# A change to a kernel

A Trainium2 kernel in raw Bass. Each change is traced through the code before it is run; then its result is given, and at the end why.

## The inputs

From the reference program:

~~~python
D_MODEL = 1024
BATCH = 1
SEQ = 512
DEPTH = 1
N_MIXERS = 3
RMS_EPS = 1e-6
RW_HEAD = 64
RW_HEADS = D_MODEL // RW_HEAD
RW_DECAY_LORA = 64
RW_AAA_LORA = 64
RW_GATE_LORA = 128
RW_LNX_EPS = 64e-5
RW_N_MIX = 6
SC_WIDTH = 3
LRU_WIDTH = D_MODEL
LRU_HEADS = 4
LRU_BLOCK = LRU_WIDTH // LRU_HEADS
LRU_CONV = 4
LRU_C = 8.0
N_EXPERTS = 16
EXPERT_FF = 2 * D_MODEL
CAPACITY_FACTOR = 2
N_LAYERS_A = (DEPTH + N_MIXERS - 1) // N_MIXERS
N_LAYERS_B = (DEPTH + N_MIXERS - 2) // N_MIXERS
N_LAYERS_C = DEPTH // N_MIXERS
kernel_name = "hybrid_rwkv7_shortconv_rglru_ecmoe_encoder"
~~~

The reference program's inputs, by name, type and shape:

~~~text
x: float32 [1, 512, 1024]
norm_mix_g: float32 [1, 1024]
norm_ffn_g: float32 [1, 1024]
router_w: float32 [1, 1024, 16]
exp_w_gate: float32 [1, 16, 1024, 2048]
exp_w_up: float32 [1, 16, 1024, 2048]
exp_w_down: float32 [1, 16, 2048, 1024]
final_norm_g: float32 [1024]
rw_mu: float32 [1, 6, 1024]
rw_w_in: float32 [1, 3, 1024, 1024]
rw_w0: float32 [1, 2, 1024]
rw_w1: float32 [1, 2, 1024, 64]
rw_w2: float32 [1, 2, 64, 1024]
rw_a0: float32 [1, 2, 1024]
rw_a1: float32 [1, 2, 1024, 64]
rw_a2: float32 [1, 2, 64, 1024]
rw_g1: float32 [1, 1024, 128]
rw_g2: float32 [1, 128, 1024]
rw_k_k: float32 [1, 1024]
rw_k_a: float32 [1, 1024]
rw_r_k: float32 [1, 16, 64]
rw_lnx_g: float32 [1, 1024]
rw_lnx_b: float32 [1, 1024]
rw_w_out: float32 [1, 1024, 1024]
sc_w_in: float32 [0, 1024, 3072]
sc_conv_w: float32 [0, 3, 1024]
sc_w_out: float32 [0, 1024, 1024]
lru_w_in: float32 [0, 1024, 2048]
lru_conv_w: float32 [0, 4, 1024]
lru_conv_b: float32 [0, 1024]
lru_w_a: float32 [0, 2, 4, 256, 256]
lru_b_a: float32 [0, 2, 1024]
lru_w_x: float32 [0, 2, 4, 256, 256]
lru_b_x: float32 [0, 2, 1024]
lru_lambda: float32 [0, 2, 1024]
lru_w_out: float32 [0, 1024, 1024]
~~~

## The kernel

This version passes the check below. Parts that the changes do not touch are left out, as marked.

~~~python
from contextlib import ExitStack
import numpy as np
import concourse.bass as bass
from concourse import mybir
F32 = mybir.dt.float32
ALU = mybir.AluOpType
ACT = mybir.ActivationFunctionType
AX_X = mybir.AxisListType.X
P = 128
D = 1024
SEQ = 512
TILES = SEQ // P
DC = D // P
HEAD = 64
HEADS = D // HEAD
HALF = 512
LORA = 64
EXPERTS = 16
CAP = 2 * SEQ // EXPERTS
FF = 2048
# ... lines 21 to 23 left out
BASE = 16
LEVELS = 2
GIVEN = 1
# ... lines 27 to 30 left out
C_ID, C_CUM, C_SCORE, C_LEVEL, C_EYE, C_TRI, C_ONES, C_HEAD, C_SEL, C_IOTA, C_END = np.cumsum(
# ... lines 32 to 56 left out
def wait_alone(eng, sem, value, tick):
    eng.wait_ge(sem, value)
    eng.sem_inc(tick, 1)
TILE_ORDER = (TILES - 1, *range(TILES - 1))
# ... lines 61 to 67 left out
def head_norm(dve, keep, t):
    chain, head_stat = keep["chain"], keep["head_stat"]
    y3 = keep["y"][:, TILE_ORDER[t], :].rearrange("p (h v) -> p h v", v=HEAD)
    def spread(i):
        return head_stat[:, i, :].unsqueeze(2).to_broadcast([P, HEADS, HEAD])
# ... lines 73 to 92 left out
def build_trunk(nc, io, out):
    scr = {
        name: nc.dram_tensor(f"scratch_{name}", shape, F32, kind="Internal").ap()
# ... lines 96 to 101 left out
    with ExitStack() as ctx:
        keep = {
            "con": ctx.enter_context(nc.sbuf_tensor("con", [P, C_END], F32)),
            "vec": ctx.enter_context(nc.sbuf_tensor("vec", [P, V_END, DC], F32)),
            "gate_low": ctx.enter_context(nc.sbuf_tensor("gate_low", [P, SEQ], F32)),
            "bonus": ctx.enter_context(nc.sbuf_tensor("bonus", [P, TILES, HEADS], F32)),
            "lent": ctx.enter_context(nc.sbuf_tensor("lent_slot", [P, DC, D], F32)),
            "w_out_load": ctx.enter_context(nc.semaphore("w_out_load")),
            "decays_in": ctx.enter_context(nc.semaphore("decays_in")),
            "sp_tick": ctx.enter_context(nc.semaphore("sp_tick")),
            "g2": ctx.enter_context(nc.sbuf_tensor("g2", [P, D], F32)),
            "g2_load": ctx.enter_context(nc.semaphore("g2_load")),
            "head_stat": ctx.enter_context(nc.sbuf_tensor("head_stat", [P, 4, HEADS], F32)),
            **{name: ctx.enter_context(nc.semaphore(name)) for name in ("centred", "squared", "spread_ready", "head_root", "bonus_step", "bonus_done", "lnx_load")},
            "chain": Chain(nc.vector, ctx.enter_context(nc.semaphore("dve_chain"))),
        }
        with nc.sbuf_tensor("y", [P, TILES, D], F32) as y:
# ... lines 119 to 121 left out
            with ExitStack() as moe:
                for name, shape in (("res", [P, TILES, D]), ("slot", [P, TILES, EXPERTS]), ("aff", [P, TILES, EXPERTS])):
                    keep[name] = moe.enter_context(nc.sbuf_tensor(name, shape, F32))
                ring = [moe.enter_context(nc.sbuf_tensor(f"ring{k}", [P, DC, D], F32)) for k in range(RING - 1)]
                keep["ring"] = [*ring[:2], keep["lent"], ring[2]]
                keep["landed"] = [[moe.enter_context(nc.semaphore(f"weights_landed{k}_{half}")) for half in range(2)] for k in range(RING)]
                mix_output(nc, io, scr, keep)
                experts(nc, io, keep, out)
def mix_inputs(nc, io, scr, keep):
    con, vec = keep["con"], keep["vec"]
    ident = con[:, C_ID:C_ID + P]
    with ExitStack() as ctx:
        def sb(name, *shape):
            return ctx.enter_context(nc.sbuf_tensor(name, list(shape), F32))
        def sem(name):
            return ctx.enter_context(nc.semaphore(name))
# ... lines 138 to 151 left out
        stat = sb("stat", P, 3, TILES)
        ps = [ctx.enter_context(nc.psum_tensor(f"mi_ps{i}", [P, HALF], F32)) for i in range(8)]
# ... lines 154 to 174 left out
        def bonus_products(pe, c):
# ... lines 176 to 178 left out
            for t in range(TILES):
                last = pe.matmul(ps[7][:, 4 * t:4 * t + 4], rk[:, P * t:P * t + P], con[:, C_SEL:C_SEL + 4], start=True, stop=True)
# ... lines 181 to 213 left out
        def _(pool):
# ... lines 215 to 230 left out
            for c in range(DC):
                pool.wait_ge(sw_done, c + 1)
                pool.dma_start(scr["sw"][c // TILES, c % TILES], tok[:, c % 2, :]).then_inc(sw_out[c % 2], 16)
                def spill(name, z, src):
                    dst = scr[name] if z is None else scr[name][z]
                    pool.dma_start(dst[:, :, c, :].rearrange("t p s -> p t s"),
                                   src.rearrange("p (t s) -> p t s", s=P)).then_inc(chunk_out, 16)
                if c == DC - 1:
                    pool.wait_ge(proj_mm, 2 * DC - 1)
                    pool.wait_ge(v_scaled, DC)
                    for k in range(DC):
                        pool.tensor_tensor(xm[1][:, k, :], scaled(k), hT[:, k, 1:SEQ + 1], ALU.add).then_inc(v_mixed, 1)
# ... lines 243 to 251 left out
        def _(act):
            for t in range(TILES):
                act.wait_ge(x_load[t], 16)
                act.activation(shift[:, 2 * t:2 * t + 2, :].rearrange("p a b -> p (a b)"), x_in[:, t, :], ACT.Square,
                               accum_out=stat[:, 0, t:t + 1]).then_inc(sq_done, 1)
                act.wait_ge(norm_max, t + 1)
                act.activation(stat[:, 1, t:t + 1], stat[:, 2, t:t + 1], ACT.Sqrt).then_inc(root_done, 1)
            act.wait_ge(low_zero, 1)
            for i, (dst, fn) in enumerate(((tw, ACT.Tanh), (xa, ACT.Copy))):
                act.wait_ge(low_mm, i + 1)
                for z in range(2):
                    rows = slice(LORA * z, LORA * z + LORA)
                    last = act.activation(dst[rows, z, :], ps[i % 2][rows, :], fn)
                last.then_inc(low_ev, 1)
            act.wait_ge(low_mm, 3)
            act.activation(keep["gate_low"][:, :], ps[0][:, :], ACT.Sigmoid).then_inc(low_ev, 1)
            for c in range(DC):
# ... lines 269 to 273 left out
                act.activation(kT[:, :], ps[2][:, :], ACT.Copy).then_inc(kr_ev, 1)
# ... lines 275 to 285 left out
                act.activation(rT[:, :], ps[3][:, :], ACT.Copy).then_inc(kr_ev, 1)
            for k in range(2):
                act.wait_ge(sw_out[k], 16 * TILES)
            for t in range(2):
                act.wait_ge(v_mm, t + 1)
                act.activation(tok[:, t, 0:HALF], ps[t][:, :], ACT.Copy).then_inc(v_ev, 1)
        @block.tensor
        def _(pe):
            pe.wait_ge(ident_load, 32)
            for t in range(TILES):
                pe.wait_ge(h_done, t + 1)
                for g in range(2):
                    for c in range(4):
                        last = pe.transpose(ps[2 * t + g][:, P * c:P * c + P], x_in[:, t, P * (4 * g + c):P * (4 * g + c + 1)], ident)
                    last.then_inc(turned, 1)
            pe.wait_ge(low_load, 16 * 5)
            pe.wait_ge(hT_done, 2 * TILES)
            for i in range(3):
                if i == 2:
                    pe.wait_ge(low_ev, 1)
                for c in range(DC):
                    pe.wait_ge(xm_done, DC * i + c + 1)
                    last = pe.matmul(ps[i % 2][:, :], low_w[:, i, c, :], xm[i % 2][:, c, :], start=c == 0, stop=c == DC - 1)
                last.then_inc(low_mm, 1)
            for c in range(DC):
# ... lines 311 to 321 left out
                for m in range(2):
# ... lines 323 to 325 left out
                    for k in range(DC):
                        if c == 0:
                            pe.wait_ge(xm_done, DC * (3 + m) + k + 1)
                        last = pe.matmul(ps[2 + m][:, :], w_ring[:, q % 2, m, k, P * (c % 2):P * (c % 2) + P],
                                         xm[(3 + m) % 2][:, k, :], start=k == 0, stop=k == DC - 1)
                    last.then_inc(proj_mm, 1)
# ... lines 332 to 345 left out
            for t in range(2):
                for k in range(DC):
                    pe.wait_ge(v_mixed, k + 1)
                    last = pe.matmul(ps[t][:, :], xm[1][:, k, P * t:P * t + P], w_v[:, k, :], start=k == 0, stop=k == DC - 1)
                last.then_inc(v_mm, 1)
            bonus_products(pe, DC - 1)
        @block.vector
        def _(dve):
# ... lines 354 to 356 left out
            for z in range(2):
                other = slice(LORA * (1 - z), LORA * (1 - z) + LORA)
                dve.memset(tw[other, z, :], 0.0)
                last = dve.memset(xa[other, z, :], 0.0)
            last.then_inc(low_zero, 1)
            for t in range(TILES):
                dve.wait_ge(sq_done, t + 1)
                dve.tensor_scalar(stat[:, 2, t:t + 1], stat[:, 0, t:t + 1], 1.0 / D, EPS, ALU.mult, ALU.add).then_inc(norm_max, 1)
                dve.wait_ge(root_done, t + 1)
                chain.link(dve.reciprocal(stat[:, 1, t:t + 1], stat[:, 1, t:t + 1]))
                dve.tensor_scalar(x_in[:, t, :], x_in[:, t, :], stat[:, 1, t:t + 1], None, ALU.mult).then_inc(h_done, 1)
            dve.wait_ge(ident_load, 32)
            for t in range(TILES):
                for g in range(2):
                    dve.wait_ge(turned, 2 * t + g + 1)
                    dve.tensor_tensor(hT[:, 4 * g:4 * g + 4, 1 + P * t:1 + P * t + P], ps[2 * t + g][:, :].rearrange("p (c s) -> p c s", s=P),
                                      vec[:, V_NORM, 4 * g:4 * g + 4].unsqueeze(2).to_broadcast([P, 4, P]), ALU.mult).then_inc(hT_done, 1)
            dve.wait_ge(hT_done, 2 * TILES)
            def mix(i, c):
                dve.scalar_tensor_tensor(out=xm[i % 2][:, c, :], in0=shift[:, c, :], scalar=vec[:, V_MU + MIXES[i], c:c + 1],
                                         in1=hT[:, c, 1:SEQ + 1], op0=ALU.mult, op1=ALU.add).then_inc(xm_done, 1)
# ... lines 378 to 388 left out
            for c in range(DC):
                for h in range(2):
# ... lines 391 to 393 left out
                    cols = slice(HALF * h, HALF * h + HALF)
                    dve.tensor_tensor(tok[:, c % 2, cols], ps[h][:, :], w0_row[:, c // TILES, cols], ALU.add).then_inc(sw_sum, 1)
# ... lines 396 to 401 left out
                dve.scalar_tensor_tensor(out=kk[:, :], in0=kT[:, :], scalar=vec[:, V_KK, c:c + 1], in1=rn[:, :],
                                         op0=ALU.mult, op1=ALU.mult).then_inc(kk_done, 1)
                dve.wait_ge(kk_done, c + 1)
                for z in range(2):
# ... lines 406 to 409 left out
                    last = dve.tensor_tensor(bz[:, z, :], kk[:, :], aT[:, z, :], ALU.mult)
                last.then_inc(keys_done, 1)
# ... lines 412 to 415 left out
                dve.scalar_tensor_tensor(out=rk[:, :], in0=rT[:, :], scalar=vec[:, V_RK, c:c + 1], in1=ts[:, :],
                                         op0=ALU.mult, op1=ALU.mult).then_inc(rk_done, 1)
# ... lines 418 to 420 left out
def recurrence(nc, io, scr, keep):
    con, y = keep["con"], keep["y"]
    ident = con[:, C_ID:C_ID + P]
    with ExitStack() as ctx:
        def sb(name, *shape):
            return ctx.enter_context(nc.sbuf_tensor(name, list(shape), F32))
        def sem(name):
            return ctx.enter_context(nc.semaphore(name))
# ... lines 429 to 440 left out
        S = [[sb(f"S{b}{q}", P, DC, HEAD) for q in range(2)] for b in range(2)]
# ... lines 442 to 447 left out
        pI = [ctx.enter_context(nc.psum_tensor(f"pI{i}", [P, HALF], F32)) for i in range(4)]
# ... lines 449 to 476 left out
        def half(n, q):
            return 1 - q if n % 2 else q
        def rows(e):
# ... lines 480 to 488 left out
        def _(sp):
            def load_decays(n):
                sp.dma_start(IN[:, SW_, :], scr["sw"][n % 2, tile(n)]).then_inc(decays_in, 16)
            def load_streams(n):
                t, b = tile(n), n % 2
                for s, src in ((R_, scr["r"][t]), (KK_, scr["kk"][t]), (BZ_, scr["bz"][b, t]), (KD_, scr["kd"][b, t])):
                    sp.dma_start(IN[:, s, :], src.rearrange("p c s -> p (c s)")).then_inc(streams_in, 16)
            def load_v(n):
                for u in range(2):
                    for e in range(2):
                        src = scr["v"][tile(n)][rows(u), :].rearrange("t (c e v) -> t e c v", e=2, v=HEAD)[:, e]
                        sp.dma_start(UV[n % 2][rows(1 - e), e, :, u, :], src).then_inc(v_in[n % 2], 16)
            def blocks(n):
# ... lines 502 to 504 left out
                for e in range(2):
                    sp.dma_start(square("blocks", 0, e),
                                 SC[n % 3][rows(e), e, :, :, 0:HEAD].rearrange("s c u t -> s (c u) t")).then_inc(blocks_out, 16)
# ... lines 508 to 511 left out
            def inverses(n):
# ... lines 513 to 522 left out
                for a, dst in enumerate((XT[n % 2], X)):
                    for e in range(2):
                        sp.dma_start(dst[rows(e), :, :], square("inverses", a, e)).then_inc(base_in, 16)
# ... lines 526 to 532 left out
            for a in range(2):
                for e in range(2):
                    sp.dma_start(square("inverses", a, e), X[rows(e), :, :]).then_inc(zeroed, 16)
# ... lines 536 to 539 left out
            for t in range(2):
                sp.wait_ge(v_ev, t + 1)
                sp.dma_start(scr["v"][t][:, HALF:D], v_stage[t][:, HALF:D]).then_inc(v_out[t], 16)
# ... lines 543 to 569 left out
            sp.dma_start(v_last, scr["v"][TILE_ORDER[0]]).then_inc(v_in[0], 16)
            sp.dma_start(keep["lnx_b"], io["rw_lnx_b"][0].partition_broadcast(P)).then_inc(keep["lnx_load"], 16)
            sp.wait_ge(prep_dve, UNITS)
            sp.dma_start(keep["lnx_g"], io["rw_lnx_g"][0].partition_broadcast(P)).then_inc(keep["lnx_load"], 16)
            sp.dma_start(keep["g2"][:, :], io["rw_g2"][0]).then_inc(keep["g2_load"], 16)
            sp.wait_ge(prep_keys, UNITS)
            sp.wait_ge(y_mm, 2 * LAST)
            sp.dma_start(keep["lent"][:, :, :], io["rw_w_out"][0].rearrange("(c p) e -> p c e", p=P)).then_inc(keep["w_out_load"], 16)
        @block.gpsimd
        def _(pool):
# ... lines 580 to 583 left out
            def base(n):
# ... lines 585 to 595 left out
                for k in range(BASE - 1):
                    r = k if b else BASE - 1 - k
                    on, cols = (slice(r + 1, BASE), slice(0, r + 1)) if b else (slice(0, r), slice(r, BASE))
# ... lines 599 to 610 left out
        def _(act):
            def decays(n):
                b, k = n % 2, n % 4
                first, last = (P, 0) if b else (0, P)
                for u in range(4):
# ... lines 616 to 624 left out
                    act.activation(p_mid[k][:, cs], two[:, :, first], ACT.Exp, scale=DECAY).then_inc(exp_done, 1)
            def turned_keys(n):
                if n:
                    act.wait_ge(s_mm, steps_summed(n - 1))
                for k in range(4):
                    act.wait_ge(tk_mm, 4 * n + k + 1)
                    act.activation(TK[:, 2 * k:2 * k + 2, :, :].rearrange("p c u s -> p (c u s)"), pS[k % 2][:, :], ACT.Copy).then_inc(tk_ev, 1)
            def negated_r(n, q):
                act.wait_ge(r_mm, 2 * n + q + 1)
                act.activation(RN[:, :, :].rearrange("p c v -> p (c v)"), (pT[0], pI[0])[q][:, :], ACT.Copy, scale=-1.0).then_inc(r_ev, 1)
            def removed(n, q):
                act.wait_ge(u_mm, 2 * n + q + 1)
                act.activation(UV[n % 2][rows(0), 0, :, half(n, q), :], pT[1 - q][rows(0), :].rearrange("p (c v) -> p c v", v=HEAD),
                               ACT.Copy).then_inc(u_ev[0], 1)
            def projected(pieces):
                for k in pieces:
# ... lines 641 to 644 left out
                    act.activation(v_stage[t % 2][:, HALF * h:HALF * h + HALF], pT[k % 2][:, :], ACT.Copy).then_inc(v_ev, 1)
# ... lines 646 to 841 left out
        def _(dve):
# ... lines 843 to 856 left out
            def queries(n, k):
# ... lines 858 to 861 left out
                ins = dve.tensor_tensor(QR[n % 3][:, :, :, rows(k)], IN[:, stream, :].rearrange("p (c u s) -> p c u s", u=2, s=HEAD),
                                         decay[:, :, span].rearrange("p c (u s) -> p c u s", s=HEAD), ALU.mult)
                if k:
                    ins.then_inc(prep_dve, 1)
            def masked(n, g):
                if g == 0 and n >= 3:
                    dve.wait_ge(y_mm, 2 * (n - 2))
                for e in range(2):
                    at = C_SCORE + P * (2 * (n % 2) + e)
                    dve.wait_ge(score_mm, 8 * n + 2 * g + e + 1)
                    dve.tensor_tensor(SC[n % 3][:, e, 2 * g:2 * g + 2, :, :].rearrange("p c u s -> p (c u) s"),
                                      pS[e][:, :].rearrange("p (k s) -> p k s", s=P),
                                      con[:, at:at + P].unsqueeze(1).to_broadcast([P, 4, P]), ALU.mult).then_inc(score_ev, 1)
            def cross(n, level, g, bank, count):
                at = C_LEVEL + HEAD * level
                dve.wait_ge(inv_mm, FILLS * n + count)
                dve.tensor_tensor(W[:, DC * g:DC * g + DC, :], pI[bank][:, :].rearrange("p (k s) -> p k s", s=HEAD),
                                  con[:, at:at + HEAD].unsqueeze(1).to_broadcast([P, DC, HEAD]), ALU.mult).then_inc(inv_ev, 1)
            def add_to(n, buffer, g, bank, count):
                into = buffer[:, DC * g:DC * g + DC, :].rearrange("p k s -> p (k s)")
                dve.wait_ge(inv_mm, FILLS * n + count)
                dve.tensor_tensor(into, into, pI[bank][:, :], ALU.add).then_inc(inv_ev, 1)
            def removed(n, q):
                dve.wait_ge(u_mm, 2 * n + q + 1)
                dve.tensor_copy(UV[n % 2][rows(1), 1, :, half(n, q), :], pT[1 - q][rows(1), :].rearrange("p (c v) -> p c v", v=HEAD))\
                   .then_inc(u_ev[1], 1)
            def add_state(n, q):
# ... lines 889 to 896 left out
                dve.tensor_tensor(into, S[b][q][:, :, :].rearrange("p c v -> p (c v)"), pT[q][:, :], ALU.add).then_inc(s_ev, 1)
            def add_y(n, e):
                dve.wait_ge(y_mm, 2 * n + e + 1)
                into = y[:, tile(n), :].rearrange("p (c e v) -> p c e v", e=2, v=HEAD)[:, :, e, :]
                src = pI[2 + e][:, :].rearrange("p (c v) -> p c v", v=HEAD)
                if n < TILES:
                    ins = dve.tensor_copy(into, src)
                else:
                    ins = dve.tensor_tensor(into, into, src, ALU.add)
# ... lines 906 to 917 left out
            for n in range(UNITS):
# ... lines 919 to 950 left out
                    add_state(n, 1)
                    masked(n + 2, 2)
                add_y(n, 0)
                if ahead:
                    masked(n + 2, 3)
                add_y(n, 1)
                if ahead:
                    b = n % 2
                    chain.link(dve.tensor_tensor(step_on[:, :], p_end[n % 4][:, :], p_mid[(n + 2) % 4][:, :], ALU.mult))
                    dve.wait_ge(s_ev, 2 * n + 2)
                    dve.tensor_tensor(S[b][0][:, :, :], carry[b][:, :, :], step_on[:, :].unsqueeze(2).to_broadcast([P, DC, HEAD]),
# ... lines 962 to 980 stand in the diff
def mix_output(nc, io, scr, keep):
    con, y, res, bonus = keep["con"], keep["y"], keep["res"], keep["bonus"]
    ident = con[:, C_ID:C_ID + P]
    with ExitStack() as ctx:
        def sb(name, *shape):
            return ctx.enter_context(nc.sbuf_tensor(name, list(shape), F32))
        def sem(name):
            return ctx.enter_context(nc.semaphore(name))
        w_out = keep["ring"][2]
        lent = keep["ring"][3]
        rows = lent[:, 0:3, :]
        g2, v_in, unread = keep["g2"], lent[:, 4:6, :], lent[:, 7, :]
        keep["squares"], keep["lnx_g"], keep["lnx_b"] = lent[:, 6, :], rows[:, 0, :], rows[:, 1, :]
        w_router = sb("w_router", P, DC, EXPERTS)
        turned_in = sb("turned_in", P, DC, P)
        h2T = sb("h2T", P, DC, P)
        stat = sb("mo_stat", P, 4, TILES)
        prob = sb("prob", P, TILES, EXPERTS)
        soft = sb("soft", P, 3, TILES)
        affT, work = sb("affT", EXPERTS, SEQ), sb("work", EXPERTS, 2, SEQ)
        top8 = sb("top8", EXPERTS, 2, 8)
        mask = sb("mask", P, TILES, EXPERTS)
        ps = [ctx.enter_context(nc.psum_tensor(f"mo_ps{i}", [P, HALF], F32)) for i in range(8)]
        v_load = [sem(f"mo_v_load{k}") for k in range(2)]
        router_load, x_load = sem("router_load"), sem("mo_x_load")
        gate_mm, gated = sem("gate_mm"), sem("gated")
        turn1, turn1_ev, out_mm, added = sem("turn1"), sem("turn1_ev"), sem("out_mm"), sem("added")
        res_squared, res_mean, res_root = sem("res_squared"), sem("res_mean"), sem("res_root")
        h2_done, turn2, turn2_ev, logit_mm = sem("h2_done"), sem("turn2"), sem("turn2_ev"), sem("logit_mm")
        shifted, exped, prob_done = sem("shifted"), sem("exped"), sem("prob_done")
        aff_turn, mask_done, mask_turn, mask_ev, count_mm = (sem(n) for n in ("aff_turn", "mask_done", "mask_turn", "mask_ev", "count_mm"))
        block = ctx.enter_context(nc.Block())
        @block.sync
        def _(sp):
            def load_block(m):
                for half in range(2):
                    load_half_block(sp, io, keep, 0, m, m, half)
            def load_v(t):
                if t >= 3:
                    sp.wait_ge(gated, 2 * (t - 1))
                sp.dma_start(v_in[:, t % 2, :], scr["v"][TILE_ORDER[t]]).then_inc(v_load[t % 2], 16)
            load_v(1)
            for name in ("lnx_g", "lnx_b"):
# ... lines 1024 to 1030 stand in the diff
            load_block(1)
            sp.wait_ge(out_mm, 2 * TILES)
            load_block(2)
            sp.wait_ge(h2_done, TILES)
            load_block(3)
        @block.gpsimd
        def _(pool):
            for t in range(1, TILES):
                pool.wait_ge(v_load[t % 2], 16 * ((t + 1) // 2))
                add_bonus(pool, keep, t, v_in[:, t % 2, :])
        @block.scalar
        def _(act):
            def first(t):
# ... lines 1044 to 1046 left out
                for g in range(2):
                    act.wait_ge(turn1, 2 * t + g + 1)
                    act.activation(turned_in[:, 4 * g:4 * g + 4, :].rearrange("p c s -> p (c s)"), ps[2 + g][:, :], ACT.Copy).then_inc(turn1_ev, 1)
            def second(t):
                act.wait_ge(added, 2 * t + 2)
                act.activation(unread, res[:, TILE_ORDER[t], :], ACT.Square, accum_out=stat[:, 0, t:t + 1]).then_inc(res_squared, 1)
                act.wait_ge(res_mean, t + 1)
                act.activation(stat[:, 2, t:t + 1], stat[:, 1, t:t + 1], ACT.Sqrt).then_inc(res_root, 1)
                if t:
                    act.wait_ge(logit_mm, t)
                for g in range(2):
                    act.wait_ge(turn2, 2 * t + g + 1)
                    act.activation(h2T[:, 4 * g:4 * g + 4, :].rearrange("p c s -> p (c s)"), ps[2 + g][:, :], ACT.Copy).then_inc(turn2_ev, 1)
            first(0)
            for t in range(1, TILES):
                first(t)
# ... lines 1063 to 1068 left out
        def _(pe):
            def gate(t):
                for h in range(2):
                    if t:
                        pe.wait_ge(gated, 2 * (t - 1) + h + 1)
                    pe.matmul(ps[h][:, :], keep["gate_low"][:, P * TILE_ORDER[t]:P * TILE_ORDER[t] + P], g2[:, HALF * h:HALF * h + HALF],
                              start=True, stop=True).then_inc(gate_mm, 1)
            def turn(t, turned):
                for g in range(2):
                    for c in range(4):
                        k = 4 * g + c
                        mm = pe.transpose(ps[2 + g][:, P * c:P * c + P], y[:, TILE_ORDER[t], P * k:P * k + P], ident)
                    mm.then_inc(turned, 1)
            def project(t, h):
                if t:
                    pe.wait_ge(added, 2 * (t - 1) + h + 1)
                for c in range(DC):
                    mm = pe.matmul(ps[4 + h][:, :], turned_in[:, c, :], w_out[:, c, HALF * h:HALF * h + HALF], start=c == 0, stop=c == DC - 1)
                mm.then_inc(out_mm, 1)
            def turn_h2(t):
                pe.wait_ge(h2_done, t + 1)
                turn(t, turn2)
            def logits(t):
                pe.wait_ge(turn2_ev, 2 * t + 2)
                for c in range(DC):
                    mm = pe.matmul(ps[6][:, EXPERTS * TILE_ORDER[t]:EXPERTS * TILE_ORDER[t] + EXPERTS], h2T[:, c, :], w_router[:, c, :], start=c == 0, stop=c == DC - 1)
# ... lines 1095 to 1097 left out
            for t in range(TILES):
# ... lines 1099 to 1101 left out
                turn(t, turn1)
# ... lines 1103 to 1111 left out
                if t:
                    if t == 1:
                        pe.wait_ge(router_load, 16)
# ... lines 1115 to 1118 left out
            for t in range(TILES):
                mm = pe.transpose(ps[7][0:EXPERTS, P * t:P * t + P], keep["aff"][:, t, :], ident)
            mm.then_inc(aff_turn, 1)
            pe.wait_ge(mask_done, 1)
            for t in range(TILES):
                mm = pe.transpose(ps[6][:, EXPERTS * t:EXPERTS * t + EXPERTS], affT[:, P * t:P * t + P], ident[0:EXPERTS, 0:EXPERTS])
            mm.then_inc(mask_turn, 1)
            pe.wait_ge(mask_ev, 1)
            pe.matmul(ps[7][:, 0:TILES * EXPERTS], con[:, C_TRI:C_TRI + P], mask[:, :, :].rearrange("p t e -> p (t e)"), start=True, stop=False)
            for t in range(TILES - 1):
                later = ps[7][:, EXPERTS * (t + 1):EXPERTS * TILES].rearrange("p (t e) -> p t e", e=EXPERTS)
                mm = pe.matmul(later, con[:, C_ONES:C_ONES + P], mask[:, t:t + 1, :].to_broadcast([P, TILES - 1 - t, EXPERTS]),
# ... lines 1131 to 1133 left out
        def _(dve):
            chain = keep["chain"]
            def first(t):
                yt = y[:, TILE_ORDER[t], :]
# ... lines 1138 to 1140 left out
                for h in range(2):
                    cols = slice(HALF * h, HALF * h + HALF)
                    dve.wait_ge(gate_mm, 2 * t + h + 1)
                    dve.tensor_tensor(yt[:, cols], yt[:, cols], ps[h][:, :], ALU.mult).then_inc(gated, 1)
            def second(t):
                rest = res[:, TILE_ORDER[t], :]
                if t == 0:
                    dve.wait_ge(x_load, 16 * 2)
                for h in range(2):
                    cols = slice(HALF * h, HALF * h + HALF)
                    dve.wait_ge(out_mm, 2 * t + h + 1)
                    dve.tensor_tensor(rest[:, cols], rest[:, cols], ps[4 + h][:, :], ALU.add).then_inc(added, 1)
                dve.wait_ge(res_squared, t + 1)
# ... lines 1154 to 1161 stand in the diff
            for t in range(1, TILES):
                first(t)
                second(t - 1)
            second(TILES - 1)
            dve.wait_ge(logit_mm, TILES)
            logits = ps[6][:, 0:TILES * EXPERTS].rearrange("p (t e) -> p t e", e=EXPERTS)
            chain.link(dve.tensor_reduce(soft[:, 0, :], logits, AX_X, ALU.max))
            dve.tensor_tensor(prob[:, :, :], logits, spread_soft(0), ALU.subtract).then_inc(shifted, 1)
            dve.wait_ge(exped, 1)
            chain.link(dve.tensor_reduce(soft[:, 1, :], prob[:, :, :], AX_X, ALU.add))
            chain.link(dve.reciprocal(soft[:, 2, :], soft[:, 1, :]))
            dve.tensor_tensor(keep["aff"][:, :, :], prob[:, :, :], spread_soft(2), ALU.mult).then_inc(prob_done, 1)
            dve.wait_ge(aff_turn, 1)
            chain.link(dve.tensor_copy(work[:, 0, :], ps[7][0:EXPERTS, :]))
# ... lines 1176 to 1180 left out
            dve.tensor_copy(mask[:, :, :].rearrange("p t e -> p (t e)"), ps[6][:, 0:TILES * EXPERTS]).then_inc(mask_ev, 1)
            dve.wait_ge(mask_ev, 1)
            dve.wait_ge(count_mm, 1)
            slot = keep["slot"][:, :, :].rearrange("p t e -> p (t e)")
            chain.link(dve.tensor_tensor(slot, ps[7][:, 0:TILES * EXPERTS], mask[:, :, :].rearrange("p t e -> p (t e)"), ALU.mult))
def experts(nc, io, keep, out):
    con, h2, res, ring, landed = keep["con"], keep["y"], keep["res"], keep["ring"], keep["landed"]
    ident = con[:, C_ID:C_ID + P]
    with ExitStack() as ctx:
        def sb(name, *shape):
            return ctx.enter_context(nc.sbuf_tensor(name, list(shape), F32))
        def sem(name):
# ... lines 1193 to 1206 stand in the diff
        gate_mm, up_mm, silu_done, hid_done = sem("e_gate_mm"), sem("up_mm"), sem("silu_done"), sem("e_hid_done")
        hid_turn, hid_ev = sem("hid_turn"), sem("hid_ev")
        down_mm, down_ev = sem("down_mm"), sem("down_ev")
        scat_mm, scat_add = sem("scat_mm"), sem("scat_add")
        row_load, norm_squared, norm_mean, norm_root, normed, stored = (
            sem(f"final_{n}") for n in ("row_load", "squared", "mean", "root", "normed", "stored"))
        sp_tick = keep["sp_tick"]
        norm_row = hid[:, :, :].rearrange("p j f -> p (j f)")
        unread = xin[:, :, :, :].rearrange("p c e s -> p (c e s)")
        DONE = 2 * TILES * (EXPERTS - 1) + GIVEN
        EARLY = slice(0, TILES - 1)
        norm_stat = sb("norm_stat", P, 4, TILES)
        out_t = out.rearrange("b (t p) d -> (b t) p d", p=P)
        PAIRS = EXPERTS // 2
        PER = 2 * WEIGHT_BLOCKS
        TURNS = PER // RING
        block = ctx.enter_context(nc.Block())
        @block.sync
        def _(sp):
            def body(i, last):
                for m in range(RING, PER if last else PER + RING):
                    slot = m % RING
                    e = 2 * i + m // WEIGHT_BLOCKS
                    before = m - RING
# ... lines 1231 to 1237 stand in the diff
            with sp.Fori(0, PAIRS - 1) as i:
                body(i, False)
            body(PAIRS - 1, True)
            sp.wait_ge(hid_turn, 2 * EXPERTS + GIVEN)
            sp.dma_start(norm_row, io["final_norm_g"].partition_broadcast(P)).then_inc(row_load, 16)
            for t in range(TILES):
                sp.wait_ge(normed, t + 1)
                sp.dma_start(out_t[t], res[:, t, :]).then_inc(stored, 16)
            sp.wait_ge(stored, 16 * TILES)
        @block.tensor
# ... lines 1248 to 1284 stand in the diff
                        for c in range(4):
                            mm = pe.transpose(pX[j][:, P * c:P * c + P], hid[:, j, :].rearrange("p (h f c) -> p h c f", h=2, c=2)[:, c // 2, c % 2, :], ident)
                        mm.then_inc(hid_turn, 1)
                    def down(j):
                        pe.wait_ge(hid_ev, 2 * n + j + 1 + GIVEN)
                        if j == 0:
                            pe.wait_ge(down_ev, 2 * n + GIVEN)
                        for half in range(2):
                            w = half_block(e, 4 + j, half)
                            for c in (2 * half, 2 * half + 1):
                                for h in range(2):
                                    for s in range(2):
# ... lines 1297 to 1354 stand in the diff
                    act.wait_ge(norm_squared, t)
                act.activation(unread, res[:, t, :], ACT.Square, accum_out=norm_stat[:, 0, t:t + 1]).then_inc(norm_squared, 1)
                if t == TILES - 2:
                    act.wait_ge(norm_mean, 1)
                    act.activation(norm_stat[:, 2, EARLY], norm_stat[:, 1, EARLY], ACT.Sqrt).then_inc(norm_root, 1)
            act.wait_ge(norm_mean, 2)
            act.activation(norm_stat[:, 2, TILES - 1:TILES], norm_stat[:, 1, TILES - 1:TILES], ACT.Sqrt).then_inc(norm_root, 1)
        @block.vector
        def _(dve):
# ... lines 1364 to 1375 stand in the diff
                    dve.wait_ge(scat_turn, n + GIVEN)
# ... lines 1377 to 1394 stand in the diff
                dve.wait_ge(norm_root, k + 1)
                keep["chain"].link(dve.reciprocal(norm_stat[:, 3, ts], norm_stat[:, 2, ts]))
                dve.wait_ge(row_load, 16)
                for t in tiles:
                    dve.scalar_tensor_tensor(out=res[:, t, :], in0=res[:, t, :], scalar=norm_stat[:, 3, t:t + 1], in1=norm_row,
                                             op0=ALU.mult, op1=ALU.mult).then_inc(normed, 1)
_INS = ["x", "norm_ffn_g", "router_w", "exp_w_gate", "exp_w_up", "exp_w_down", "final_norm_g", "rw_w_in", "rw_w0", "rw_w1",
        "rw_w2", "rw_a1", "rw_a2", "rw_g1", "rw_g2", "rw_lnx_g", "rw_lnx_b", "rw_w_out"]
def kernel(**inputs):
    import concourse.bacc as bacc
    from concourse.bass_utils import run_bass_kernel_spmd
    nc = bacc.Bacc("TRN2", target_bir_lowering=False, num_devices=1)
    arrays, io = {}, {}
    def give(name, a):
        a = np.ascontiguousarray(a)
        arrays[f"in_{name}"] = a
        io[name] = nc.dram_tensor(f"in_{name}", a.shape, mybir.dt.from_np(a.dtype), kind="ExternalInput").ap()
    for name in _INS:
        give(name, inputs[name])
    rows = np.concatenate([np.asarray(inputs[n]).reshape(-1, D)
                           for n in ("norm_mix_g", "rw_mu", "rw_a0", "rw_k_k", "rw_k_a", "rw_r_k")], axis=0)
    give("vectors", rows.reshape(V_END, DC, P).transpose(2, 0, 1))
    give("consts", constants())
    out = nc.dram_tensor("out", (1, SEQ, D), F32, kind="ExternalOutput").ap()
    build_trunk(nc, io, out)
    r = run_bass_kernel_spmd(nc, [arrays], core_ids=[0])
    return r.results[0]["out"]
~~~

## The check

Each version is built for the chip and then run in the instruction-level simulator with its race detector on. The run must end, and the outputs must be finite and agree with the reference within bounds. A version can fail by a data race, a semaphore race, a deadlock, NaN or inf, wrong values, a read of memory that it has not written, or a refusal by the build. The simulator fills memory that was never written with NaN and refuses most reads of bytes that still belong to an earlier tile.

## Change 1, to the kernel above

~~~diff
--- before.py
+++ after.py
@@ -962,19 +962,17 @@
                                       ALU.mult).then_inc(state_ready, 1)
 WEIGHT_BLOCKS = 6
 RING = 4
-def weight_block(io, expert, m):
-    half = slice(D * (m // 2), D * (m // 2) + D) if m < 4 else slice(D * (m - 4), D * (m - 4) + D)
-    if m < 4:
-        w = io["exp_w_gate" if m % 2 == 0 else "exp_w_up"]
-        return w[0, bass.ds(expert, 1), :, half].rearrange("a (c p) f -> p (a c) f", p=P)
-    return None
+def up_rows(io, expert, m, half):
+    w = io["exp_w_gate" if m < 2 else "exp_w_up"]
+    k = 4 * (m % 2) + 2 * half
+    return w[0, bass.ds(expert, 1), :, :].rearrange("a (p k) f -> p (a k) f", p=P)[:, k:k + 2, :]
 def down_rows(io, expert, j, half):
     rows = io["exp_w_down"][0, bass.ds(expert, 1), D * j:D * j + D, :]
     return rows.rearrange("a (s h p c) d -> p (a s) h (c d)", s=2, h=2, p=P)[:, :, half, :]
 def load_half_block(sp, io, keep, expert, m, slot, half):
     ks = slice(DC // 2 * half, DC // 2 * half + DC // 2)
     if m < 4:
-        src, dst = weight_block(io, expert, m)[:, ks, :], keep["ring"][slot][:, ks, :]
+        src, dst = up_rows(io, expert, m, half), keep["ring"][slot][:, ks, :].rearrange("p (k f) d -> p k (f d)", k=2)
     else:
         src, dst = down_rows(io, expert, m - 4, half), keep["ring"][slot][:, ks, :].rearrange("p (s c) d -> p s (c d)", s=2)
     sp.dma_start(dst, src).then_inc(keep["landed"][slot][half], 16)
@@ -1024,7 +1022,7 @@
                 sp.dma_start(keep[name], io[f"rw_{name}"][0].partition_broadcast(P)).then_inc(keep["lnx_load"], 16)
             sp.dma_start(rows[:, 2, :], io["norm_ffn_g"][0].partition_broadcast(P)).then_inc(x_load, 16)
             sp.dma_start(res[:, :, :], io["x"].rearrange("b (t p) d -> p (b t) d", p=P)).then_inc(x_load, 16)
-            sp.dma_start(w_router[:, :, :], io["router_w"][0].rearrange("(c p) e -> p c e", p=P)).then_inc(router_load, 16)
+            sp.dma_start(w_router[:, :, :], io["router_w"][0].rearrange("(p c) e -> p c e", p=P)).then_inc(router_load, 16)
             load_v(2)
             load_block(0)
             load_v(3)
@@ -1154,8 +1152,9 @@
                 dve.tensor_scalar(stat[:, 1, t:t + 1], stat[:, 0, t:t + 1], 1.0 / D, EPS, ALU.mult, ALU.add).then_inc(res_mean, 1)
                 dve.wait_ge(res_root, t + 1)
                 chain.link(dve.reciprocal(stat[:, 3, t:t + 1], stat[:, 2, t:t + 1]))
-                dve.scalar_tensor_tensor(out=y[:, TILE_ORDER[t], :], in0=rest, scalar=stat[:, 3, t:t + 1], in1=rows[:, 2, :],
-                                         op0=ALU.mult, op1=ALU.mult).then_inc(h2_done, 1)
+                dve.scalar_tensor_tensor(out=y[:, TILE_ORDER[t], :].rearrange("s (k p) -> s p k", p=P),
+                                         in0=rest.rearrange("s (p k) -> s p k", p=P), scalar=stat[:, 3, t:t + 1],
+                                         in1=rows[:, 2, :].rearrange("s (p k) -> s p k", p=P), op0=ALU.mult, op1=ALU.mult).then_inc(h2_done, 1)
             def spread_soft(i):
                 return soft[:, i, :].unsqueeze(2).to_broadcast([P, TILES, EXPERTS])
             first(0)
@@ -1193,14 +1192,13 @@
             return ctx.enter_context(nc.semaphore(name))
         pick = sb("pick", P, TILES, 2, CAP)
         gated_pick = sb("gated_pick", P, TILES, 2, CAP)
-        scatter = sb("scatter", P, SEQ)
+        scatter = sb("scatter", P, 2, SEQ)
         xin = sb("xin", P, DC, 2, CAP)
-        silu = sb("silu", P, HALF)
+        silu = sb("silu", P, 2, HALF)
         hid = sb("hid", P, 2, HALF)
         hidT = sb("hidT", P, 2, 4, P)
         yexp = sb("yexp", P, D)
-        pG, pU = (ctx.enter_context(nc.psum_tensor(n, [P, HALF], F32)) for n in ("pG", "pU"))
-        pD, pX, pO = ([ctx.enter_context(nc.psum_tensor(f"{n}{i}", [P, HALF], F32)) for i in range(2)] for n in ("pD", "pX", "pO"))
+        pG, pU, pD, pX = ([ctx.enter_context(nc.psum_tensor(f"{n}{i}", [P, HALF], F32)) for i in range(2)] for n in ("pG", "pU", "pD", "pX"))
         picked, gate_picked = sem("picked"), sem("gate_picked")
         gath_mm, gath_ev = sem("gath_mm"), sem("gath_ev")
         scat_turn, scat_ev = sem("scat_turn"), sem("scat_ev")
@@ -1231,7 +1229,7 @@
                     n, kind = 2 * i + before // WEIGHT_BLOCKS, before % WEIGHT_BLOCKS
                     for half in range(2):
                         if kind < 4:
-                            wait_alone(sp, (gate_mm, up_mm)[kind % 2], 4 * n + 2 * (kind // 2) + half + 1, sp_tick)
+                            wait_alone(sp, (gate_mm, up_mm)[kind // 2], 4 * n + 2 * (kind % 2) + half + 1, sp_tick)
                         else:
                             wait_alone(sp, down_mm, 4 * n + 2 * (kind - 4) + half + 1, sp_tick)
                         load_half_block(sp, io, keep, e, m % WEIGHT_BLOCKS, slot, half)
@@ -1248,37 +1246,39 @@
         def _(pe):
             for given in (gath_mm, scat_turn, hid_turn):
                 pe.sem_inc(given, GIVEN)
-            def body(i):
+            def gather(i, g):
+                for c in range(4):
+                    k = 4 * g + c
+                    for t in range(TILES):
+                        mm = pe.matmul(pX[g][:, P * c:P * c + P], h2[:, t, P * k:P * k + P],
+                                       pick[:, t].rearrange("p e s -> p (e s)"), start=t == 0, stop=t == TILES - 1)
+                mm.then_inc(gath_mm, 1)
+            def spread(n, e):
+                pe.wait_ge(down_ev, 2 * n + 2 + GIVEN)
+                pe.wait_ge(scat_ev, n + 1 + GIVEN)
+                for u in range(2 * TILES):
+                    t, h = u // 2, u % 2
+                    if u >= 2:
+                        pe.wait_ge(scat_add, 2 * TILES * n + u - 1 + GIVEN)
+                    pe.matmul(pG[h][:, :], scatter[:, e, P * t:P * t + P], yexp[:, HALF * h:HALF * h + HALF], start=True,
+                              stop=True).then_inc(scat_mm, 1)
+            def body(i, first=False, last=False):
                 def half_block(e, m, half):
                     n = WEIGHT_BLOCKS * e + m
                     slot = n % RING
                     pe.wait_ge(landed[slot][half], 16 * (TURNS * i + n // RING + 1))
                     return ring[slot]
-                def gather(g):
-                    pe.wait_ge(gath_ev, 2 * i + GIVEN)
-                    pe.wait_ge(scat_ev, 2 * i + GIVEN)
-                    pe.wait_ge(hid_ev, 4 * i + GIVEN)
-                    for c in range(4):
-                        k = 4 * g + c
-                        for t in range(TILES):
-                            mm = pe.matmul(pX[g][:, P * c:P * c + P], h2[:, t, P * k:P * k + P],
-                                           pick[:, t].rearrange("p e s -> p (e s)"), start=t == 0, stop=t == TILES - 1)
-                    mm.then_inc(gath_mm, 1)
-                pe.wait_ge(picked, i + 1)
-                gather(0)
                 for e in range(2):
                     n = 2 * i + e
-                    def up_down(which, psum, m):
+                    def up_block(which, psum, m):
                         for half in range(2):
-                            w = half_block(e, m, half)
-                            if e == 0 and m == 0:
-                                if half == 1:
-                                    gather(1)
-                                pe.wait_ge(gath_ev, 2 * i + half + 1 + GIVEN)
-                            for k in range(DC // 2 * half, DC // 2 * half + DC // 2):
-                                for s in range(2):
-                                    mm = pe.matmul(psum[HEAD * s:HEAD * s + HEAD, :], xin[:, k, e, :], w[:, k, HALF * s:HALF * s + HALF],
-                                                   start=k == 0, stop=k == DC - 1)
+                            w = half_block(e, m, half)[:, :, :].rearrange("p k d -> p (k d)")
+                            for r in (2 * half, 2 * half + 1):
+                                k = 4 * (m % 2) + r
+                                for f in range(4):
+                                    s = f % 2
+                                    mm = pe.matmul(psum[f // 2][HEAD * s:HEAD * s + HEAD, :], xin[:, k, e, :],
+                                                   w[:, FF * r + HALF * f:FF * r + HALF * f + HALF], start=k == 0, stop=k == DC - 1)
                             mm.then_inc(which, 1)
                     def turn(j):
                         pe.wait_ge(hid_done, 2 * n + j + 1 + GIVEN)
@@ -1297,58 +1297,77 @@
                                         mm = pe.matmul(pD[h][HEAD * s:HEAD * s + HEAD, :], hidT[:, j, c, HEAD * s:HEAD * s + HEAD],
                                                        w[:, 4 * half + 2 * s + c % 2, HALF * h:HALF * h + HALF], start=j == 0 and c == 0, stop=j == 1 and c == 3)
                             mm.then_inc(down_mm, 1)
+                    if first and e == 0:
+                        pe.wait_ge(picked, 1)
+                        for g in range(2):
+                            gather(0, g)
+                    if e == 0:
+                        pe.wait_ge(gath_ev, 2 * i + 2 + GIVEN)
                     pe.wait_ge(silu_done, 2 * n + GIVEN)
-                    up_down(gate_mm, pG, 0)
+                    if not first:
+                        pe.wait_ge(scat_add, 2 * TILES * (n - 1) + GIVEN)
+                    up_block(gate_mm, pG, 0)
                     pe.wait_ge(gate_picked, n + 1 + GIVEN)
+                    pe.wait_ge(hid_ev, 2 * n + GIVEN)
                     for t in range(TILES):
                         mm = pe.transpose(pX[0][:, P * t:P * t + P], gated_pick[:, t].rearrange("p e s -> p (e s)"), ident)
                     mm.then_inc(scat_turn, 1)
+                    up_block(gate_mm, pG, 1)
                     pe.wait_ge(hid_done, 2 * n + GIVEN)
-                    up_down(up_mm, pU, 1)
-                    pe.wait_ge(silu_done, 2 * n + 1 + GIVEN)
-                    up_down(gate_mm, pG, 2)
+                    for m in (2, 3):
+                        up_block(up_mm, pU, m)
+                    pe.wait_ge(silu_done, 2 * n + 2 + GIVEN)
+                    if not (first and e == 0):
+                        spread(n - 1, 1 - e)
                     pe.wait_ge(scat_ev, n + 1 + GIVEN)
-                    turn(0)
-                    up_down(up_mm, pU, 3)
-                    down(0)
-                    turn(1)
-                    down(1)
-                    pe.wait_ge(down_ev, 2 * n + 2 + GIVEN)
-                    for u in range(2 * TILES):
-                        t, h = u // 2, u % 2
-                        if u >= 2:
-                            pe.wait_ge(scat_add, 2 * TILES * n + u - 1 + GIVEN)
-                        else:
-                            pe.wait_ge(scat_add, 2 * TILES * n + GIVEN)
-                        pe.matmul(pO[h][:, :], scatter[:, P * t:P * t + P], yexp[:, HALF * h:HALF * h + HALF], start=True,
-                                  stop=True).then_inc(scat_mm, 1)
-            with pe.Fori(0, PAIRS) as i:
+                    if e == 1 and not last:
+                        pe.wait_ge(picked, i + 2)
+                        for g in range(2):
+                            gather(i + 1, g)
+                    for j in range(2):
+                        if e == 1 and not last:
+                            pe.wait_ge(gath_ev, 2 * i + 2 + j + 1 + GIVEN)
+                        turn(j)
+                    for j in range(2):
+                        down(j)
+            body(0, first=True)
+            with pe.Fori(1, PAIRS - 1) as i:
                 body(i)
+            body(PAIRS - 1, last=True)
+            pe.wait_ge(scat_add, 2 * TILES * (EXPERTS - 1) + GIVEN)
+            spread(EXPERTS - 1, 1)
         @block.scalar
         def _(act):
             for given in (gath_ev, scat_ev, hid_ev, silu_done, down_ev):
                 act.sem_inc(given, GIVEN)
-            def body(i):
+            def gathered(i):
                 for g in range(2):
                     act.wait_ge(gath_mm, 2 * i + g + 1 + GIVEN)
                     act.activation(xin[:, 4 * g:4 * g + 4].rearrange("p c e s -> p (c e s)"), pX[g][:, :], ACT.Copy).then_inc(gath_ev, 1)
+            def body(i, first=False, last=False):
                 for e in range(2):
                     n = 2 * i + e
+                    act.wait_ge(scat_turn, n + 1 + GIVEN)
+                    if not first:
+                        act.wait_ge(scat_mm, 2 * TILES * (n - 1))
+                    act.activation(scatter[:, e, :], pX[0][:, :], ACT.Copy).then_inc(scat_ev, 1)
+                    act.wait_ge(gate_mm, 4 * n + 4)
+                    act.wait_ge(hid_done, 2 * n + GIVEN)
                     for j in range(2):
-                        act.wait_ge(gate_mm, 4 * n + 2 * j + 2)
-                        act.wait_ge(hid_done, 2 * n + j + GIVEN)
-                        act.activation(silu[:, :], pG[:, :], ACT.Silu).then_inc(silu_done, 1)
-                        if j == 0:
-                            act.wait_ge(scat_turn, n + 1 + GIVEN)
-                            act.activation(scatter[:, :], pX[0][:, :], ACT.Copy).then_inc(scat_ev, 1)
+                        act.activation(silu[:, j, :], pG[j][:, :], ACT.Silu).then_inc(silu_done, 1)
+                    if e == 1 and not last:
+                        gathered(i + 1)
                     for j in range(2):
                         act.wait_ge(hid_turn, 2 * n + j + 1 + GIVEN)
                         act.activation(hidT[:, j].rearrange("p c s -> p (c s)"), pX[j][:, :], ACT.Copy).then_inc(hid_ev, 1)
                     act.wait_ge(down_mm, 4 * n + 4)
                     for h in range(2):
                         act.activation(yexp[:, HALF * h:HALF * h + HALF], pD[h][:, :], ACT.Copy).then_inc(down_ev, 1)
-            with act.Fori(0, PAIRS) as i:
+            gathered(0)
+            body(0, first=True)
+            with act.Fori(1, PAIRS - 1) as i:
                 body(i)
+            body(PAIRS - 1, last=True)
             for t in range(TILES):
                 act.wait_ge(scat_add, DONE + 2 * t + 2)
                 if t:
@@ -1364,12 +1383,17 @@
             for given in (hid_done, scat_add, gate_picked):
                 dve.sem_inc(given, GIVEN)
             iota = con[:, C_IOTA:C_IOTA + CAP]
-            def body(i):
-                dve.wait_ge(gath_mm, 2 * i + GIVEN)
-                dve.wait_ge(gate_picked, 2 * i + GIVEN)
+            def choose(i):
                 dve.tensor_tensor(pick[:, :, :, :], iota.unsqueeze(1).unsqueeze(1).to_broadcast([P, TILES, 2, CAP]),
                                   keep["slot"][:, :, bass.ds(2 * i, 2)].unsqueeze(3).to_broadcast([P, TILES, 2, CAP]),
                                   ALU.is_equal).then_inc(picked, 1)
+            def add_spread(n):
+                for u in range(2 * TILES):
+                    t, h = u // 2, u % 2
+                    dve.wait_ge(scat_mm, 2 * TILES * n + u + 1)
+                    cols = res[:, t, HALF * h:HALF * h + HALF]
+                    dve.tensor_tensor(cols, cols, pG[h][:, :], ALU.add).then_inc(scat_add, 1)
+            def body(i, first=False, last=False):
                 dve.wait_ge(picked, i + 1)
                 for e in range(2):
                     n = 2 * i + e
@@ -1377,18 +1401,23 @@
                     dve.tensor_tensor(gated_pick[:, :, :, :], pick[:, :, e:e + 1, :].to_broadcast([P, TILES, 2, CAP]),
                                       keep["aff"][:, :, bass.ds(n, 1)].unsqueeze(3).to_broadcast([P, TILES, 2, CAP]),
                                       ALU.mult).then_inc(gate_picked, 1)
+                    if e == 1 and not last:
+                        dve.wait_ge(gath_mm, 2 * i + 2 + GIVEN)
+                        dve.wait_ge(gate_picked, n + 1 + GIVEN)
+                        choose(i + 1)
+                    dve.wait_ge(silu_done, 2 * n + 2 + GIVEN)
+                    dve.wait_ge(up_mm, 4 * n + 4)
+                    dve.wait_ge(hid_turn, 2 * n + GIVEN)
                     for j in range(2):
-                        dve.wait_ge(silu_done, 2 * n + j + 1 + GIVEN)
-                        dve.wait_ge(up_mm, 4 * n + 2 * j + 2)
-                        dve.wait_ge(hid_turn, 2 * n + GIVEN)
-                        dve.tensor_tensor(hid[:, j, :], silu[:, :], pU[:, :], ALU.mult).then_inc(hid_done, 1)
-                    for u in range(2 * TILES):
-                        t, h = u // 2, u % 2
-                        dve.wait_ge(scat_mm, 2 * TILES * n + u + 1)
-                        cols = res[:, t, HALF * h:HALF * h + HALF]
-                        dve.tensor_tensor(cols, cols, pO[h][:, :], ALU.add).then_inc(scat_add, 1)
-            with dve.Fori(0, PAIRS) as i:
+                        dve.tensor_tensor(hid[:, j, :], silu[:, j, :], pU[j][:, :], ALU.mult).then_inc(hid_done, 1)
+                    if not (first and e == 0):
+                        add_spread(n - 1)
+            choose(0)
+            body(0, first=True)
+            with dve.Fori(1, PAIRS - 1) as i:
                 body(i)
+            body(PAIRS - 1, last=True)
+            add_spread(EXPERTS - 1)
             for k, (ts, tiles) in enumerate(((EARLY, range(TILES - 1)), (slice(TILES - 1, TILES), (TILES - 1,)))):
                 dve.wait_ge(norm_squared, tiles[-1] + 1)
                 dve.tensor_scalar(norm_stat[:, 1, ts], norm_stat[:, 0, ts], 1.0 / D, EPS, ALU.mult, ALU.add).then_inc(norm_mean, 1)
~~~

### Trace

1. Hunks in order.
   - `up_rows` replaces `weight_block`. A gate/up block is now 4 contraction rows by all 2048 columns, with row = 8p + k.
   - `w_router` is loaded as `(p c)`.
   - h2 is written to `y` with its channels permuted.
   - `scatter` and `silu` become doubled. The PSUM list becomes pG, pU, pD and pX, two each, and pO is gone.
   - The SP wait picks `kind // 2` and `kind % 2`.
   - PE: `gather` moves out of the body, `spread` is split out, `up_block` replaces `up_down`, and body 0 and the last body are peeled. Spread of expert n-1 moves into body n, in pG.
   - ACT: `gathered` is split out, both silus run together, and there is a `scat_mm` wait.
   - DVE: `choose` and `add_spread` are split out, with peeling to match.

2. Do the weight bytes match between DMA and matmul? Source: `"a (p k) f -> p (a k) f"` gives [128, 8, 2048], sliced `k:k+2` with k = 4(m%2)+2·half. Destination: four 1024-wide rows seen as [128, 2, 2048]. Shapes agree. In `up_block`, `FF * r + HALF * f` for half 1, r = 2 is column 4096, which is ring row 4, the first row of `ks` for half 1. Its contraction index is 4(m%2)+2, the same k as in the DMA. Bank f//2, partitions 64·(f%2), holds FF columns 512f onward, so bank j holds 1024j + 512s. That is the earlier meaning of `hid[:, j, :]`, so `down` still fits.

3. Is channel 8p+k on partition p everywhere? The h2 write puts input 8p+k at position 128k+p. `turn` and `gather` take columns `P*k:P*k+P`, so partition p carries channel 8p+k. Router weights use `(p c)`, the same mapping. The norm gain in `rows[:, 2, :]` is viewed with `(p k)` like `rest`. `res` itself stays in natural order, as the scatter and the output need. `turn(t, turn1)` reads `y` before h2 overwrites it, and `w_out` keeps its natural layout. Each operand of the new `scalar_tensor_tensor` is [128,128,8], all three in SBUF pages with start partition 0. Legal.

4. Accumulation bits: four groups run interleaved over k, two per bank, on partitions 0-63 and 64-127. The Trainium skill's PSUM page puts the cleared zero region at bank × quadrants written, so `start` of s = 1 leaves s = 0 alone. The gated-pick transposes between gate blocks 0 and 1 go to pX[0], another bank.

5. Space: eight PSUM tiles of 2 KiB fill eight banks. SBUF in `experts`: lent 32 + ring 96 + y 16 + res 16 + slot/aff 0.5 + gate_low 2 + g2 4 + small 0.5 = 167 KiB, and local tiles 2+2+4+4+4+4+4+4 = 28 KiB. This gives about 195 KiB plus `con` and `vec`. Their column counts are left out; from the visible uses `con` looks like 6 to 7 KiB and `vec` under 1 KiB, giving near 203 against about 208. The growth is 4 KiB. The exact total cannot be formed.

6. SP reuse: gate blocks are kinds 0 and 1, each giving two `gate_mm`, so expert n ends at 4n+4. `4 * n + 2 * (kind % 2) + half + 1` on `(gate_mm, up_mm)[kind // 2]` matches the matmul that last reads that half. PE consumes 0,1,2,3,4,5, the ring order, so prefetch cannot wait on a later block. `landed` targets, 16·(3i + n//4 + 1), are unchanged.

7. PE body n = 0. `picked` ≥ 1 from `choose(0)`. The gathers raise `gath_mm` to 3, ACT `gathered(0)` raises `gath_ev` to 3, and PE waits for 3. Gate 0 follows, then `gate_picked` ≥ 2, `hid_ev` ≥ 1 (given), transposes and `scat_turn` 2. Gate 1 and the up blocks follow, then `silu_done` ≥ 3. No spread. `scat_ev` ≥ 2, then turns and downs. ACT supplies scatter, silu, hidT and yexp in that order; DVE supplies gated_pick and hid. No cycle.

8. Body n = 1 (e = 1, first). pG was last read by silu 0; `silu_done` ≥ 3 covers it. Spread(0, 0) waits `down_ev` ≥ 3 and `scat_ev` ≥ 2, after `silu_done` ≥ 5. Its u ≥ 2 waits need add u-2 done: count u-1 plus GIVEN, exact. DVE writes hid(1) and then adds; hid(1) needs only up_mm 8, silu 5 and hid_turn 3, all before the spread in PE order. `choose(1)` waits `gath_mm` ≥ 3 and `gate_picked` ≥ 3, so old pick readers are finished. PE waits `picked` ≥ 2, and DVE issues it before hid. No deadlock.

9. Can `gathered(i+1)` overwrite xin while PE still reads it for e = 1? ACT waits on `gath_mm` of gather(i+1), issued after all up blocks of e = 1. The TensorE page says MATMULs complete in program order, so the reads are over. The turns then wait `gath_ev` ≥ 2i+4+j, so pX[j] has been copied out before it is rewritten.

10. Middle body n = 6. pG holds spread(4) from body 5. `scat_add` ≥ 8·5+1 = 41 means adds of experts 0 to 4 are done. ACT rewrites scatter[0], whose last reader is spread(4); `scat_mm` ≥ 40 is exactly spreads 0 to 4. At n = 2 it is 8, spread(0). `first` skips the wait only at n = 0 and 1, where each half is fresh. scatter index `1 - e` equals (n-1)%2.

11. yexp single buffer: ACT rewrites it after `down_mm` 4n+4, and spread(n-1) precedes those downs in the PE queue. silu pair: `hid_done` ≥ 2n+1 covers both halves of n-1. pU: the same wait on PE. hid: `hid_turn` ≥ 2n+1. hidT: the turns of n follow the downs of n-1. gated_pick: `dve.wait_ge(scat_turn, n + GIVEN)` stays printed.

12. Do DVE adds to `res` from consecutive spreads need ordering? Spread(n) can start only after PE waited `scat_add` ≥ 8n+1 in body n+1, and each add waits on its `scat_mm`, so the chain closes. Bank conflicts: ACT silu on pG follows gate matmuls that follow that same wait.

13. Tail: body 7 is last with no gather(8). PE waits 8·15+1 = 121, then spread(15, 1). DVE runs `add_spread(15)`, raising `scat_add` from 121 to 129. ACT waits DONE+2t+2 = 123 up to 129. SP loads norm_row into hid after `hid_turn` ≥ 33, all turns. `unread` over xin comes long after its readers. Loops 1..6 plus two peeled bodies make eight pairs, and `picked` reaches 8.

14. Weighing: no fault found. The riskiest new access is spread's write of pG across DVE's adds and ACT's silu, closed by `pe.wait_ge(scat_add, 2 * TILES * (n - 1) + GIVEN)` and `silu_done` ≥ 2n+3. What remains is the unseen part of the SBUF total. The forecast is a pass.

Verdict before the run: it passes the check (chance of passing: 88 in 100).

### Result

The version passed the check. It also gave the right result on a Trainium2 chip.

## Why change 1 passed

A near version failed with a data race:

~~~text
PsumBankConflict: PSUM bank conflict (core 0): PE WRITE(pG0) and the earlier DVE READ(pG0) both use PSUM bank 0, partitions 0-31, and nothing orders them: the earlier instruction is DVE instruction #700 and engine PE is only synchronized with DVE instructions through #699.
Prior Instruction I-8735 : DVE TensorTensor wait:S[scat_mm]>=119 out=[dt.float32@res_set+3072:[[4096, 128], [1, 512]]] in=[dt.float32@res_set+3072:[[4096, 128], [1, 512]], dt.float32@pG0_set:[[512, 128], [1, 512]]] op=AluOpType.add  update:S[scat_add]++1
[cut]
~~~

From that version to this one:

~~~diff
--- before.py
+++ after.py
@@ -1335,4 +1335,5 @@
                 body(i)
             body(PAIRS - 1, last=True)
+            pe.wait_ge(scat_add, 2 * TILES * (EXPERTS - 1) + GIVEN)
             spread(EXPERTS - 1, 1)
         @block.scalar
~~~

The easiest place to break is the last spread. Inside a body, the gate matmuls and the spread share pG, and `pe.wait_ge(scat_add, 2 * TILES * (n - 1) + GIVEN)` comes before them, except in the peeled first body. `spread(EXPERTS - 1, 1)` stands after the last body, so no such wait precedes it. Its first two matmuls skip the inner wait, which is only for `if u >= 2`.

The tail line `pe.wait_ge(scat_add, 2 * TILES * (EXPERTS - 1) + GIVEN)` supplies it: 8·15 + 1 = 121, one given plus 120 adds, all those of experts 0 to 14.

The near version lacks exactly that line. Its message names a DVE add waiting for `scat_mm` >= 119, with `res` at 3072. Since 119 = 8·14 + 6 + 1, this is expert 14, u = 6, tile 3, half 0, reading pG0. The PE write to pG0 is therefore most likely u = 0 of spread 15. The inner wait of spread 14 at u = 7 demands 8·14 + 6 + 1 = 119, which is 118 adds and stops at u = 5. That agrees with "only synchronized" through the preceding DVE instruction.

The rule comes from the message and from the PSUM page: two engines on one bank and quadrant need an order. The chip run gave the right result; the near version on a chip is not run.

The trace in hindsight. Step 13 decided it, with 121 before `spread(15, 1)`; step 10 did the middle trips.

Step 12 is false at both ends: "Spread(n) can start only after PE waited `scat_add` ≥ 8n+1 in body n+1". Body 1 skips that wait through `if not first`, harmlessly because no spread precedes it, and spread 15 has no body 16; its wait is the tail line.

Step 14 credits the body wait for the pG risk. That covers the middle trips, but the last spread rests on the tail wait of step 13.

Step 5 rested on left-out column counts and an estimate; the pass settles that the build found space.

To carry over. When a loop is software-pipelined so that one stage runs after the last body, check that the stage gets its own copy of each wait the body made before reusing a PSUM bank, unless an earlier wait already covers the last reader, and count that wait against the last reader.
